# A change to a kernel

A Trainium2 kernel in raw Bass. Each change is traced through the code before it is run; then its result is given, and at the end why.

## The inputs

From the reference program:

~~~python
D_MODEL = 1024
BATCH = 1
SEQ = 512
DEPTH = 2
HEAD_DIM = 64
N_EVEN = (DEPTH + 1) // 2
N_ODD = DEPTH // 2
A_HEADS = D_MODEL // (4 * HEAD_DIM)
B_HEADS = D_MODEL // (2 * HEAD_DIM)
IDX_HEADS = 8
IDX_DIM = 64
TOPK_MAX = 256
C_HEADS = D_MODEL // HEAD_DIM
C_KV_HEADS = C_HEADS // 4
WINDOW = 128
FFN_HIDDEN = ((8 * D_MODEL // 3 + 255) // 256) * 256
Q_BLOCK = 128
NORM_EPS = 1e-6
EVEN_SIZES = (A_HEADS * 2 * HEAD_DIM,
              A_HEADS * 2 * HEAD_DIM,
              A_HEADS * 2 * HEAD_DIM,
              B_HEADS * HEAD_DIM,
              HEAD_DIM,
              HEAD_DIM,
              IDX_HEADS * IDX_DIM,
              IDX_DIM,
              IDX_HEADS)
EVEN_COLS = sum(EVEN_SIZES)
ODD_SIZES = (C_HEADS * HEAD_DIM, C_KV_HEADS * HEAD_DIM, C_KV_HEADS * HEAD_DIM)
ODD_COLS = sum(ODD_SIZES)
N_MIXERS = 2
N_A_LAYERS = (DEPTH + N_MIXERS - 1) // N_MIXERS
N_B_LAYERS = DEPTH // N_MIXERS
SSM_EXPAND = 2
D_INNER = SSM_EXPAND * D_MODEL
def setup_inputs(seed=0):
    out = dict(first_inputs(seed))
    for name, value in second_inputs(seed + 1).items():
        if name != "x":
            out[name + "_2"] = value
    return out
def setup_inputs(seed=0):
    import zlib
    import numpy as np
    out = dict(_drawn_inputs(seed))
    spreads = {}
    factors = {'norm_mix': 2.715,
     'norm_ffn': 4.725,
     'qn_a': 8.0,
     'kn_a': 8.0,
     'lam_q1': 5.867,
     'lam_k1': 8.0,
     'lam_q2': 5.776,
     'lam_k2': 8.0,
     'subln_a': 8.0,
     'qn_b': 8.0,
     'kn_b': 8.0,
     'qn_c': 8.0,
     'kn_c': 8.0,
     'sinks_c': 45.48,
     'cv_norm_2': 68.178,
     'cv_b_pw1_2': 162.968,
     'cv_dw_b_2': 200.0,
     'cv_ln_b_2': 114.229,
     'cv_b_pw2_2': 83.731,
     'ssm_norm_2': 5.618,
     'ssm_conv_b_2': 8.0,
     'ssm_d_2': 57.224,
     'ssm_gate_norm_2': 8.0,
     'cv_ln_g_2': 48.234,
     'ffn_norm_2': 6.909}
    for name, (base, spread) in spreads.items():
        noise = np.random.default_rng([zlib.crc32(name.encode()), seed]).standard_normal(out[name].shape)
        drawn = base * np.exp(spread * noise) if base else spread * noise
        out[name] = __import__('jax').numpy.asarray(drawn.astype(out[name].dtype))
    for name, factor in factors.items():
        out[name] = (out[name] * factor).astype(out[name].dtype)
    return out
~~~

## The kernel

This version passes the check below. Parts that the changes do not touch are left out, as marked.

~~~python
import math
from contextlib import ExitStack
import concourse.bass as bass
from concourse import mybir
ALU = mybir.AluOpType
ACT = mybir.ActivationFunctionType
AX_X = mybir.AxisListType.X
F32 = mybir.dt.float32
F32R = mybir.dt.float32r
P = 128
S = 512
NT = S // P
D = 1024
DC = D // P
HD = 64
F = 2816
FC = F // P
SLOT_W = 256
SLOT_K = 8
A_HEADS, B_HEADS, I_HEADS, C_HEADS, KV_HEADS = 4, 8, 8, 16, 4
# ... lines 21 to 27 left out
PE_TAPS = [9, 9, 9, 9, 9, 10, 14, 15]
# ... lines 29 to 33 left out
N_EVEN, N_ODD, N_SSM, N_CV = 12, 7, 21, 8
# ... lines 35 to 40 left out
    at, out = 0, {}
# ... lines 42 to 46 left out
SLOT = slot_bases(8)
ROWS = {}
def stack_rows():
    at = 0
# ... lines 51 to 54 left out
    at = 128
# ... lines 56 to 62 left out
    at = 256
# ... lines 64 to 68 left out
stack_rows()
# ... lines 70 to 79 stand in the diff
    order = [("n0", 0, 1), ("even", 13, 13), ("n1", 0, 1), ("n2", 0, 1), ("n3", 0, 1),
# ... lines 81 to 90 left out
def build(nc, t, out, sublayers=8):
    with ExitStack() as ctx:
        def sem(name):
            return ctx.enter_context(nc.semaphore(name))
        base = [(nc.sbuf_base + 63) // 64 * 64]
        def place(name, shape, dt=F32, offset=None):
            nbytes = 4
            for n in shape[1:]:
                nbytes *= n
            if offset is None:
                offset = base[0]
                base[0] += (nbytes + 31) // 32 * 32
            return nc.alloc_sbuf_tensor_at(name, shape, dt, offset=offset)
# ... lines 104 to 114 left out
        ones = place("ones", [P, P])
# ... lines 116 to 118 left out
        after = place("after", [P, P])
        dist_off = base[0]
        dist = place("dist", [P, S])
# ... lines 122 to 124 left out
        mod = place("mod", [P, 96])
        cond = place("cond", [P, DC])
# ... lines 127 to 136 left out
        root = [place(f"root{j}", [P, S]) for j in range(2)]
# ... lines 138 to 146 left out
        def in_big(name, shape, kb, dt=F32):
            nbytes = 4
            for n in shape[1:]:
                nbytes *= n
            assert kb * KB + nbytes <= big_size, name
            return place(name, shape, dt, offset=big + int(kb * KB))
# ... lines 153 to 155 left out
        lam_prod = in_big("lam_prod", [1, 2, HD], 21)
# ... lines 157 to 164 stand in the diff
        iq = in_big("iq", [P, 4, S], 24)
# ... lines 166 to 171 left out
        dist_sel = in_big("dist_sel", [P, 3, S], 62)
        neg_logit = [in_big(f"neg_logit{j}", [P, S], 68 + 2 * j) for j in range(2)]
# ... lines 174 to 181 stand in the diff
        eps_col = {1e-6: place("eps6", [P, 1]), 1e-5: place("eps5", [P, 1])}
# ... lines 183 to 219 left out
        bank = [ctx.enter_context(nc.psum_tensor(f"bank{j}", [P, S], F32)) for j in range(8)]
# ... lines 221 to 225 left out
# ... lines 226 to 235 stand in the diff
# ... lines 236 to 242 left out
        x_sq_summed = sem("x_sq_summed")
        root_done = sem("root_done")
        rinv_ready = sem("rinv_ready")
        rinv_spread = sem("rinv_spread")
        h_scaled = sem("h_scaled")
        h_shifted = sem("h_shifted")
        h_rounded = sem("h_rounded")
        h_ready = sem("h_ready")
        gains_ready = sem("gains_ready")
# ... lines 252 to 270 left out
        idx_summed = sem("idx_summed")
# ... lines 272 to 346 left out
        O_UNITS = NT * C_HEADS // 2
# ... lines 348 to 381 left out
        SQ_BASE, ROOT_BASE = square_counts(n_sub)
# ... lines 383 to 392 left out
# ... lines 393 to 403 stand in the diff
        LATE = {5: 0, 7: 1}
        SPREAD = {0: 0, 1: 1, 2: 2, 3: 3, 4: 4, 6: 5, 8: 6}
        NORM_EPS = {0: 1e-6, 1: 1e-6, 2: 1e-6, 3: 1e-6}
# ... lines 407 to 425 left out
        def _(sp):
# ... lines 427 to 461 left out
            def load_slot(n, parts):
                if n >= 2:
                    sp.wait_ge(w_split, 2 * (n - 1))
                for at, src in parts:
                    sp.dma_start(w_raw[n % 2][:, 0:src.shape[0] // P, at:at + src.shape[1]],
                                 src.rearrange("(k p) m -> p k m", p=P)).then_inc(w_full[n % 2], 16)
            def load_ada(g):
# ... lines 469 to 507 stand in the diff
                        g, k0 = divmod(j, 3)
                        nk = 8 if k0 < 2 else FC - 16
                        sp.wait_ge(w_split, i * 12 + 2 * (n0 + j - 1))
# ... lines 511 to 515 left out
            even = [[(0, we[:, BK:BK + HD]), (64, we[:, BK:BK + HD]), (128, we[:, IK:IK + HD]), (192, we[:, IK:IK + HD])],
# ... lines 517 to 535 stand in the diff
# ... lines 536 to 631 left out
        def _(pool):
            step = [0]
            def then(ins):
                step[0] += 1
                ins.then_inc(consts, 1)
                pool.wait_ge(consts, step[0])
# ... lines 638 to 640 left out
            then(pool.memset(ones[:], 1.0))
# ... lines 642 to 647 stand in the diff
            then(pool.iota(dist_win[:], pattern=[[-1, 2 * P]], base=P, channel_multiplier=1, allow_small_or_imprecise_dtypes=True))
            then(pool.affine_select(out=upto[:], in_=upto[:], compare_op=ALU.is_ge, fill=0.0, base=0,
# ... lines 650 to 970 left out
        def _(pe):
            freed = [None] * 8
            def take(b, by, count):
                if freed[b] is not None:
                    pe.wait_ge(*freed[b])
                freed[b] = (by, count)
                return bank[b]
# ... lines 978 to 1018 left out
            def norm_sums(nn):
                take(4, root_done, ROOT_BASE[f"n{nn}"] + 1)
                pe.wait_ge(x_sq_added, 6 * nn + 6)
                if nn in LATE:
                    pe.matmul(bank[4][:], ones[:], tmp[0][:], start=True, stop=False)
                    pe.wait_ge(x_squared, DC * nn + DC)
                    pe.matmul(bank[4][:], ones[:], sq[1][:], start=False, stop=True).then_inc(x_sq_summed, 1)
                    return
                pe.wait_ge(x_squared, DC * nn + DC)
                for i in range(NT):
                    tok = slice(P * i, P * i + P)
                    pe.matmul(bank[4][:, i:i + 1], tmp[0][:, tok], ones[:, 0:1], start=True, stop=False)
                    ins = pe.matmul(bank[4][:, i:i + 1], sq[1][:, tok], ones[:, 0:1], start=False, stop=True)
                ins.then_inc(x_sq_summed, 1)
            def spread(nn):
                pe.wait_ge(rinv_ready, ROOT_BASE[f"n{nn}"] + 1)
                take(4, h_scaled, H_BASE[nn] + DC)
                for i in range(NT):
                    ins = pe.matmul(bank[4][:, P * i:P * i + P], norm_col[:, i:i + 1].to_broadcast([P, P]), ident[:],
                                    start=True, stop=True)
                ins.then_inc(rinv_spread, 1)
            def h_chunk(nh):
                def wait(k):
                    if nh in LATE:
                        pe.wait_ge(xg_ready, DC * LATE[nh] + k + 1)
# ... lines 1044 to 1060 stand in the diff
            pe.transpose(bank[5][:, 0:n], rows[0:n, 0, :], ident[0:n, 0:n]).then_inc(rows_t, 1)
            freed[5] = (cols_ready, 1)
            for c in range(DC):
                take(c % 4, x_ready, c + 1)
                for i in range(NT):
# ... lines 1066 to 1075 stand in the diff
                for s in range(1, NSTACK):
# ... lines 1077 to 1141 left out
            def swiglu(f, nh, then_norm):
# ... lines 1143 to 1152 left out
                def gate_up(i):
                    for j, (by, c0) in enumerate((gate_freed, (gated, m0 + AHEAD))):
# ... lines 1155 to 1177 stand in the diff
                def down_step(i, waits):
                    for g in range(2):
                        m = 2 * i + g
                        if waits:
# ... lines 1182 to 1184 left out
                        for k0 in range(3):
# ... lines 1186 to 1188 left out
                            slot_cm(i * 6 + (n0 + j), (n0 + j) % 2, lambda k: a_hi[:, k, :], lambda k: a_lo[:, k, :],
                                    [bank[2 * g], bank[2 * g + 1]], nk=8 if k0 < 2 else FC - 16, k0=8 * k0,
                                    first=k0 == 0, last=k0 == 2)
                down_step(0, False)
                down_step(1, True)
                norm_sums(then_norm)
# ... lines 1195 to 1201 stand in the diff
                U = len(units)
                hw = S * nyb // heads
# ... lines 1204 to 1234 left out
                def tile_back(k):
                    pe.wait_ge(y_scaled, u0["y"] + k + 1)
# ... lines 1237 to 1241 left out
# ... lines 1242 to 1249 stand in the diff
                        do_values(step - 3)
# ... lines 1251 to 1260 stand in the diff
# ... lines 1261 to 1263 left out
# ... lines 1264 to 1270 stand in the diff
# ... lines 1271 to 1273 left out
# ... lines 1274 to 1295 stand in the diff
            if n_sub > 1:
                swiglu(0, 1, follows(2))
            if n_sub > 2:
                odd_pe(pe, take, slot_cm, half_cm, slot_tok, h_chunk)
                out_project(SLOT["out1"], 24, lambda k: oy_hi[:, k, :], lambda k: oy_lo[:, k, :],
                            before=lambda k: pe.wait_ge(o_ylow, 4 * k + 4), then_norm=follows(3))
# ... lines 1302 to 1477 left out
        def _(act):
            chain = [0]
            def link(ins):
                chain[0] += 1
                ins.then_inc(act_chain, 1)
                act.wait_ge(act_chain, chain[0])
# ... lines 1484 to 1500 left out
            def norm_squares(nn, c0=0, c1=DC):
                for c in range(c0, c1):
                    act.wait_ge(x_ready, XR[nn] + c + 1)
                    if c >= 3:
                        act.wait_ge(x_sq_added, 6 * nn + c - 2)
                    act.activation(sq[c % 2][:] if c else tmp[0][:], x_cm[:, c, :], ACT.Square).then_inc(x_squared, 1)
# ... lines 1507 to 1525 left out
            def rms(name, summed, width, eps):
                act.wait_ge(*summed)
                r = ROOT_BASE[name]
                in_cols = name[0] == "n" and int(name[1]) in SPREAD
# ... lines 1530 to 1536 stand in the diff
                    act.wait_ge(h_scaled, H_BASE[nn] + c + 1)
                    shift = mod[:, SHIFT_COL[nn] + c:SHIFT_COL[nn] + c + 1] if nn < 4 else 0.0
                    act.activation(h_hi[:, c, :], stage[c % 4][:], ACT.Identity, bias=shift).then_inc(h_rounded, 1)
            def project(parts, base_slot, sq0, root0, qk0, dests, after_slot=None):
# ... lines 1541 to 1549 left out
                for s, part in enumerate(parts):
# ... lines 1551 to 1578 left out
                    if after_slot is not None:
# ... lines 1580 to 1586 stand in the diff
                for step in range(U + 8):
                    if step < U:
# ... lines 1589 to 1604 left out
                    if 2 <= step < U + 2:
# ... lines 1606 to 1609 left out
                        if T >= 2:
# ... lines 1611 to 1616 stand in the diff
                            if kind == "diff":
                                act.wait_ge(pv_done, u0["t"] + (k + 1) * hpl)
# ... lines 1619 to 1663 left out
            def round_slots(base, n):
# ... lines 1665 to 1677 stand in the diff
                    act.activation(ik[:], bank[1][:], ACT.Copy).then_inc(plain_copied, 1)
                elif s == 1:
                    v = bank[2 + m][:].rearrange("p (i w) -> p i w", i=2)
                    act.activation(bv[:, 2 * m:2 * m + 2, :], v[:, :, 0:HD], ACT.Copy)
                    act.activation(iw[:, 2 * m:2 * m + 2, :], v[:, :, HD:HD + I_HEADS], ACT.Copy,
                                   scale=I_HEADS ** -0.5).then_inc(plain_copied, 1)
                elif s in (2, 3):
                    c = 2 * (s - 2) + m
                    act.activation(iq[:, c, :], bank[(2 * s + m) % 4][:], ACT.Copy).then_inc(plain_copied, 1)
                else:
# ... lines 1688 to 1695 stand in the diff
                if not 4 <= s < 10:
                    return
                for v in range(4 * (s - 4), 4 * (s - 4) + 4):
                    i, h = idx_units[v]
                    act.wait_ge(idx_summed, v + 1)
# ... lines 1701 to 1705 left out
# ... lines 1706 to 1713 stand in the diff
# ... lines 1714 to 1980 left out
        def _(dve):
            chain = [0]
            def link(ins):
# ... lines 1984 to 1993 stand in the diff
                r = ROOT_BASE[name] + job
                dve.wait_ge(root_done, r + 1)
                dve.reciprocal(root[r % 2][:], root[r % 2][:]).then_inc(rinv_ready, 1)
                dve.wait_ge(rinv_ready, r + 1)
# ... lines 1998 to 2025 left out
            def final_norm():
                ri = rinv_cols(8)
                for c in range(DC):
# ... lines 2029 to 2032 left out
                    if c >= 2:
# ... lines 2034 to 2054 stand in the diff
                dve.wait_ge(rinv_ready, r + 1)
                dve.scalar_tensor_tensor(out=dst, in0=bank[b][:], scalar=g, in1=root[r % 2][:], op0=ALU.mult, op1=ALU.mult
                                         ).then_inc(qk_normed, 1)
            def add_squares(nn, c0, c1):
                for c in range(max(c0, 1), min(c1, DC - 1)):
                    dve.wait_ge(x_squared, DC * nn + c + 1)
                    if c >= 2:
                        dve.wait_ge(x_sq_added, 6 * nn + c - 1)
                    dve.tensor_tensor(tmp[0][:], tmp[0][:], sq[c % 2][:], ALU.add).then_inc(x_sq_added, 1)
# ... lines 2064 to 2081 left out
            def swiglu(f, gate, nn=None):
# ... lines 2083 to 2086 left out
                def gate_up(i):
                    if nn in LATE:
                        for q in range(2):
                            dve.wait_ge(w_used, i * 4 + (2 * n0 + q + 1))
                            dve.wait_ge(gated, i * 2 + (m0 + q + AHEAD - 1))
                            dve.tensor_tensor(sq[q][:], bank[q][:], ri[:], ALU.mult).then_inc(g_scaled, 1)
                        for q in range(2):
                            dve.wait_ge(silu_done, i * 2 + (m0 + q + 1))
                            dve.tensor_tensor(sq[q][:], sq[q][:], ri[:], ALU.mult).then_inc(s_scaled, 1)
                    for q in range(2):
                        dve.wait_ge(w_used, i * 4 + (2 * n0 + 2 + q + 1))
                        if nn in LATE:
                            dve.wait_ge(s_scaled, i * 2 + (l0 + q + 1))
                        else:
                            dve.wait_ge(silu_done, i * 2 + (m0 + q + 1))
                        dve.wait_ge(a_ready, i * 2 + (m0 + AHEAD))
                        dve.tensor_tensor(tmp[q][:], sq[q][:], bank[2 + q][:], ALU.mult).then_inc(gated, 1)
                    for q in range(2):
                        dve.wait_ge(a_rounded, i * 2 + (m0 + q + 1))
# ... lines 2106 to 2136 stand in the diff
                    if m >= 1:
                        add_squares(then_norm, 2 * m - 2, 2 * m)
                    for q in range(2):
# ... lines 2140 to 2143 left out
                        else:
                            dve.scalar_tensor_tensor(out=x_cm[:, c, :], in0=bank[c % 4][:], scalar=mod[:, gate + c:gate + c + 1],
                                                     in1=x_cm[:, c, :], op0=ALU.mult, op1=ALU.add).then_inc(x_ready, 1)
# ... lines 2147 to 2150 left out
            dve.wait_ge(rows_t, 1)
# ... lines 2152 to 2161 stand in the diff
            link(ins)
            def later_params():
# ... lines 2164 to 2176 left out
                    dve.tensor_copy(cols[:, P * s:P * s + n], bank[5][:, P * (s - 1):P * (s - 1) + n]).then_inc(cols_ready, 1)
# ... lines 2178 to 2185 stand in the diff
            make_gain(0, 8, "norm_mix", 0).then_inc(gains_ready, 1)
            norm(0)
            dve.wait_ge(h_ready, DC)
            link(dve.tensor_scalar(tmp[0][:, 0:P], dist[:, S - P:S], BIG / 10, SCORE_MASKED, ALU.is_ge, ALU.mult))
            idx_units = [(i, h) for i in range(1, NT) for h in range(I_HEADS)]
# ... lines 2191 to 2234 left out
            for s in range(N_EVEN):
# ... lines 2236 to 2244 stand in the diff
                    index_add(s)
# ... lines 2246 to 2252 stand in the diff
                slope = [2.0 ** (-8.0 * (h + 1) / heads) for h in range(heads)]
                for step in range(U + 8):
                    if step < U:
                        i, h = units[step]
                        w = width(i)
                        for m in range(npair):
# ... lines 2259 to 2269 left out
                            if kind == "win":
                                link(dve.tensor_reduce(lc, neg, AX_X, ALU.min))
# ... lines 2272 to 2280 stand in the diff
                        w = width(i)
                        dve.wait_ge(exp_done, u0["s"] + 2 * u + 2)
# ... lines 2283 to 2291 left out
                    for k in range(L):
# ... lines 2293 to 2330 left out
                        if step == (k + 1) * hpl + 6:
                            dve.wait_ge(y_rounded, Y + 1)
                            c0 = chunk0 + 4 * (k % nyb)
                            dve.tensor_tensor(h_lo[:, c0:c0 + 4, P * i:P * i + P],
                                              y_wide_buf[Y % 2][:].rearrange("p (c q) -> p c q", q=P),
                                              h_hi[:, c0:c0 + 4, P * i:P * i + P].bitcast(F32), ALU.subtract
# ... lines 2337 to 2349 stand in the diff
# ... lines 2350 to 2400 left out
~~~

## The check

Each version is built for the chip and then run in the instruction-level simulator with its race detector on. The run must end, and the outputs must be finite and agree with the reference within bounds. A version can fail by a data race, a semaphore race, a deadlock, NaN or inf, wrong values, a read of memory that it has not written, or a refusal by the build. The simulator fills memory that was never written with NaN and refuses most reads of bytes that still belong to an earlier tile.

## Change 1, to the kernel above

~~~diff
--- before.py
+++ after.py
@@ -70,10 +70,9 @@
 NSTACK = 5
 N_FIRST_LOADS = 10
 N_LATER_LOADS = 16
-ADA_FIRST, ADA_PROJ, ADA_EVEN, ADA_ALL = 8, 21, 30, 48
-ADA_PER_STEP = 2
+ADA_BLOCKS, ADA_FIRST, ADA_PROJ = 24, 4, 10
 ADA_RING = 6
-N_CONSTS = 15
+N_CONSTS = 20
 AHEAD = 2
 STACK_ROWS = [ROWS["rows0"], ROWS["rows1"], ROWS["rows2"], 128, (TAPS - 16) * DC]
 def square_counts(sublayers):
@@ -157,8 +156,9 @@
         lam_sum = in_big("lam_sum", [1, 2], 22)
         lam_exp = in_big("lam_exp", [1, 2], 22.5)
         lam_val = in_big("lam_val", [1, 1], 23)
-        ada_w = [in_big(f"ada_w{j}", [P, 4, SLOT_W], 46 + 4 * j if j < 2 else 72 + 4 * (j - 2)) for j in range(ADA_RING)]
-        ada_acc = [in_big(f"ada_acc{j}", [P, SLOT_W], 54 + j) for j in range(2)]
+        ada_at = [46, 50, 72, 76, 80, 84, 24, 28]
+        ada_w = [in_big(f"ada_w{j}", [P, 4, SLOT_W], ada_at[j]) for j in range(ADA_RING + 2)]
+        ada_row = in_big("ada_row", [P, 2 * SLOT_W], 54)
         aq = in_big("aq", [P, 4, S], 0)
         ak = in_big("ak", [P, 4, S], 8)
         bq = in_big("bq", [P, 4, S], 16)
@@ -174,8 +174,7 @@
         prob = [in_big(f"prob{j}", [P, S], 72 + 2 * j) for j in range(4)]
         prob_t = [in_big(f"prob_t{j}", [P, S], 80 + 2 * j) for j in range(2)]
         y_tok = [in_big(f"y_tok{j}", [P, S], 84 + 2 * j) for j in range(2)]
-        ada_piece = [root[j // 2][:, SLOT_W * (j % 2):SLOT_W * (j % 2) + SLOT_W] for j in range(4)]
-        ada_sum = [dist[:, 0:SLOT_W], dist[:, SLOT_W:2 * SLOT_W]]
+        ada_pick = place("ada_pick", [P, 1])
         spare = place("spare", [P, 1])
         norm_col = place("norm_col", [P, NT])
         stage = tmp + sq
@@ -226,10 +225,11 @@
         w_split = sem("w_split")
         w_used = sem("w_used")
         consts = sem("consts")
-        ada_full = [sem(f"ada_full{j}") for j in range(ADA_RING)]
-        ada_dve = sem("ada_dve")
-        ada_piece_in = [sem(f"ada_piece_in{j}") for j in range(4)]
+        ada_full = [sem(f"ada_full{j}") for j in range(ADA_RING + 2)]
+        ada_used = sem("ada_used")
+        ada_copied = sem("ada_copied")
         ada_col = sem("ada_col")
+        ada_added = sem("ada_added")
         rows_t = sem("rows_t")
         cols_ready = sem("cols_ready")
         cond_ready = sem("cond_ready")
@@ -393,11 +393,15 @@
         def col_range(name, j, n):
             r = ROWS[name] + j
             return cols[:, r:r + n]
+        idx_units = [(i, h) for i in range(1, NT) for h in range(I_HEADS)]
         def ada_half(g, half):
-            hg = 2 * g + half
-            if g >= ADA_PROJ:
-                return half, 2 * ADA_PROJ // ADA_RING + g - ADA_PROJ
-            return hg % ADA_RING, hg // ADA_RING
+            if g < 2 * ADA_PROJ:
+                return (2 * g + half) % ADA_RING, (2 * g + half) // ADA_RING
+            late = 2 * g + half - 4 * ADA_PROJ
+            if late % 4 < 2:
+                before = len([q for q in range(4 * ADA_PROJ) if q % ADA_RING == late % 4])
+                return late % 4, before + late // 4
+            return ADA_RING + late % 4 - 2, late // 4
         def h_made():
             return H_BASE[8]
         H_BASE = {0: 0, 1: 8, 2: 16, 3: 24, 4: 32, 6: 40, "ln": 48, 8: 56}
@@ -469,39 +473,27 @@
                 l, c0 = divmod(g * SLOT_W, 6 * D)
                 for half in range(2):
                     buf, _ = ada_half(g, half)
-                    if g >= ADA_PROJ:
-                        last = g - 1 if g > ADA_PROJ else ADA_PROJ - ADA_RING // 2
-                        sp.wait_ge(ada_dve, 8 * last + 4 * half + 4)
-                    elif g >= ADA_RING // 2:
-                        sp.wait_ge(ada_dve, 8 * (g - 3) + 4 * half + 4)
+                    late = 2 * g + half - 4 * ADA_PROJ
+                    if late >= 4:
+                        sp.wait_ge(ada_used, 2 * g + half - 4 + 1)
+                    elif late >= 2:
+                        sp.wait_ge(idx_summed, len(idx_units))
+                    elif late >= 0:
+                        sp.wait_ge(ada_used, max(q for q in range(4 * ADA_PROJ) if q % ADA_RING == late) + 1)
+                    elif 2 * g + half >= ADA_RING:
+                        sp.wait_ge(ada_used, 2 * g + half - ADA_RING + 1)
                     src = t["ada_w"][l, 512 * half:512 * half + 512, c0:c0 + SLOT_W]
                     sp.dma_start(ada_w[buf][:], src.rearrange("(k p) m -> p k m", p=P)).then_inc(ada_full[buf], 16)
             def load_swiglu(f):
                 wg, wu, wd = FFN_W[f]
                 n0 = SLOT[f"gu{f}"]
-                def pieces(i, j):
-                    first = SLOT_W * (ADA_EVEN - ADA_ALL // 2 - 2 * ADA_PER_STEP)
-                    for q in range(8 * j, 8 * j + 8):
-                        t_, k = divmod(q, 8)
-                        sp.wait_ge(ada_dve, i * 16 + (8 * ADA_EVEN - 32 - 3 + q))
-                        src = t["ada_w"][1, P * k:P * k + P, bass.ds(i * (ADA_PER_STEP * SLOT_W) + (first + SLOT_W * t_), SLOT_W)]
-                        sp.dma_start(ada_piece[q % 4], src).then_inc(ada_piece_in[q % 4], 16)
-                def gate_up(i, with_ada):
+                def gate_up(i):
                     for j, w in enumerate((wg, wu)):
                         sp.wait_ge(w_split, i * 4 + 2 * (n0 + j - 1))
                         sp.dma_start(w_raw[(n0 + j) % 2][:], w.rearrange("(k p) m -> p k m", p=P)[
                             :, :, bass.ds(i * SLOT_W, SLOT_W)]).then_inc(w_full[(n0 + j) % 2], 16)
-                        if with_ada:
-                            pieces(i, j)
-                if f == 0:
-                    for i in range(2):
-                        gate_up(i, False)
-                    sp.wait_ge(h_ready, H_BASE[1] + DC)
-                    with sp.Fori(2, FC // 2) as i:
-                        gate_up(i, True)
-                else:
-                    with sp.Fori(0, FC // 2) as i:
-                        gate_up(i, False)
+                with sp.Fori(0, FC // 2) as i:
+                    gate_up(i)
                 n0 = SLOT[f"down{f}"]
                 with sp.Fori(0, 2) as i:
                     for j in range(6):
@@ -517,19 +509,19 @@
                     [(0, we[:, BV:BV + HD]), (64, we[:, IW:IW + I_HEADS])]]
             for c0 in (IQ, BQ, AQ, AK, AV):
                 even += [[(0, we[:, c0 + 256 * j:c0 + 256 * j + 256])] for j in range(2)]
-            for g in range(3):
+            for g in range(5):
                 load_ada(g)
             for n in range(2):
                 load_slot(n, even[n])
-            for g in range(3, ADA_FIRST):
+            for g in range(5, 2 * ADA_FIRST):
                 load_ada(g)
             even += [[(0, t["w_out"][0][:, 256 * m:256 * m + 256])] for m in range(4)]
             for n in range(N_EVEN):
                 load_slot(n + 2, even[n + 2])
                 if n == 0:
                     later_loads()
-                load_ada(ADA_FIRST + n)
-            for g in range(ADA_PROJ - 1, ADA_EVEN):
+                load_ada(2 * ADA_FIRST + n)
+            for g in range(2 * ADA_PROJ, 2 * ADA_BLOCKS):
                 load_ada(g)
             for m in range(2, 4):
                 load_slot(SLOT["out0"] + m, even[SLOT["out0"] + m])
@@ -642,6 +634,9 @@
             then(pool.memset(head_ones[:], 0.0))
             then(pool.memset(head_ones[0:HD, 0:HD], 1.0))
             then(pool.memset(head_ones[HD:P, HD:P], 1.0))
+            then(pool.memset(ada_pick[:], 0.0))
+            for j in range(4):
+                then(pool.memset(ada_pick[32 * j:32 * j + 1, :], 1.0))
             then(pool.memset(upto[:], 1.0))
             then(pool.memset(after[:], 1.0))
             then(pool.iota(dist[:], pattern=[[-1, S]], base=S - P, channel_multiplier=1, allow_small_or_imprecise_dtypes=True))
@@ -1044,17 +1039,28 @@
                     else:
                         pe.wait_ge(h_ready, H_BASE[nh] + k + 1)
                 return wait
-            ada_at = [0]
-            def ada_sums(upto_group):
-                for g in range(ada_at[0], upto_group):
-                    if g == 8:
-                        pe.wait_ge(gains_ready, 1)
-                    pe.wait_ge(ada_dve, 8 * g + 8)
-                    for j in range(2):
-                        ins = pe.matmul(bank[7][:, 2 * g + j:2 * g + j + 1], ada_acc[g % 2][:, P * j:P * j + P], ones[:, 0:1],
-                                        start=True, stop=True)
-                    ins.then_inc(ada_col, 1)
-                ada_at[0] = max(ada_at[0], upto_group)
+            def ada_rows(g, half):
+                buf, uses = ada_half(g, half)
+                if g % 2 == 0 and half == 0:
+                    take(7, ada_copied, g // 2 + 1)
+                    if g >= 2:
+                        pe.wait_ge(ada_added, g // 2)
+                pe.wait_ge(ada_full[buf], 16 * (uses + 1))
+                at = SLOT_W * (g % 2)
+                for j in range(4):
+                    ins = pe.matmul(bank[7][32 * j:32 * j + 32, at:at + SLOT_W],
+                                    cond[:, 4 * half + j:4 * half + j + 1].to_broadcast([P, 32]), ada_w[buf][:, j, :],
+                                    start=half == 0, stop=half == 1)
+                ins.then_inc(ada_used, 1)
+            def ada_columns(b):
+                pe.wait_ge(ada_copied, b + 1)
+                for j in range(4):
+                    ins = pe.matmul(bank[7][:, j:j + 1], ada_row[:, P * j:P * j + P], ada_pick[:], start=True, stop=True)
+                ins.then_inc(ada_col, 1)
+            def ada_block(b):
+                for g in (2 * b, 2 * b + 1):
+                    for half in range(2):
+                        ada_rows(g, half)
             pe.wait_ge(consts, 2)
             pe.wait_ge(params_in, 16 * N_FIRST_LOADS)
             n = STACK_ROWS[0]
@@ -1066,10 +1072,14 @@
                     ins = pe.transpose(bank[c % 4][:, P * i:P * i + P], x_tok[:, i, P * c:P * c + P], ident[:])
                 ins.then_inc(x_t, 1)
             pe.wait_ge(consts, N_CONSTS)
-            ada_sums(ADA_FIRST - 1)
-            norm_sums(0)
-            ada_sums(ADA_FIRST)
-            spread(0)
+            pe.wait_ge(cond_ready, 1)
+            for b in range(ADA_FIRST):
+                if b == 2:
+                    norm_sums(0)
+                ada_block(b)
+                if b == 2:
+                    spread(0)
+                ada_columns(b)
             def later_rows():
                 pe.wait_ge(params_later, 16 * N_LATER_LOADS)
                 take(5, cols_ready, NSTACK)
@@ -1155,23 +1165,8 @@
                         pe.wait_ge(by, i * 2 + c0)
                         slot_cm(i * 2 + (n0 + j), (n0 + j) % 2, lambda k: h_hi[:, k, :], lambda k: h_lo[:, k, :],
                                 [bank[2 * j], bank[2 * j + 1]])
-                def late_ada_sums(i):
-                    for t_ in range(ADA_PER_STEP):
-                        pe.wait_ge(ada_dve, i * 16 + (8 * ADA_EVEN - 16 + 8 * t_ + 8))
-                        for j in range(2):
-                            at = 2 * ADA_EVEN - 4 + 2 * t_ + j
-                            ins = pe.matmul(bank[7][:, bass.ds(i * 4 + at, 1)], ada_sum[t_][:, P * j:P * j + P], ones[:, 0:1],
-                                            start=True, stop=True)
-                        ins.then_inc(ada_col, 1)
-                if f == 0:
-                    take(7, gains_ready, 3)
-                    with pe.Fori(1, FC // 2 - 1) as i:
-                        gate_up(i)
-                        late_ada_sums(i)
-                    gate_up(FC // 2 - 1)
-                else:
-                    with pe.Fori(1, FC // 2) as i:
-                        gate_up(i)
+                with pe.Fori(1, FC // 2) as i:
+                    gate_up(i)
                 pe.wait_ge(silu_done, m0 + FC)
                 n0 = SLOT[f"down{f}"]
                 x0 = DC * (2 * f + 2)
@@ -1195,7 +1190,7 @@
                 spread(then_norm)
                 for b in range(4):
                     freed[b] = (x_ready, x0 + 5 + b)
-            def attention(name, scores, blocks, values, npair, nyb, u0, heads, waits=(), ring=3, back=7, ada=None):
+            def attention(name, scores, blocks, values, npair, nyb, u0, heads, waits=(), ring=3, back=7, ada_step=None):
                 for w in waits:
                     pe.wait_ge(*w)
                 units = [(i, h) for i in range(NT) for h in range(heads)]
@@ -1242,8 +1237,6 @@
                 for step in range(U + 3):
                     if step < U:
                         do_scores(step)
-                    if ada is not None and step >= 6:
-                        ada_sums(min(ada + (step - 6) // 2, ADA_EVEN))
                     if 2 <= step < U + 2:
                         do_turn(step - 2)
                     if step >= 3:
@@ -1251,10 +1244,10 @@
                         while done_rows < NT * nyb and (done_rows + 1) * (heads // nyb) <= step - 3 - 1:
                             tile_back(done_rows)
                             done_rows += 1
+                    ada_step(step)
                 while done_rows < NT * nyb:
                     tile_back(done_rows)
                     done_rows += 1
-            idx_units = [(i, h) for i in range(1, NT) for h in range(I_HEADS)]
             def index_scores(v):
                 i, h = idx_units[v]
                 b = 5 + v % 2
@@ -1264,7 +1257,10 @@
                 pe.matmul(bank[b][:, 0:w], iq[lo:lo + HD, h // 2, P * i:P * i + P], ik[lo:lo + HD, 0:w],
                           start=True, stop=True).then_inc(idx_summed, 1)
             def after_even(s):
-                ada_sums(ADA_FIRST + s)
+                if s % 2 == 1:
+                    ada_block(ADA_FIRST + s // 2)
+                elif s >= 2:
+                    ada_columns(ADA_FIRST + s // 2 - 1)
                 if s == 2:
                     later_rows()
                 if 4 <= s < 10:
@@ -1274,22 +1270,31 @@
             EVEN_PARTS = [("qk", "plain"), ("tok", 72), ("plain", "plain"), ("plain", "plain"), ("qk", "qk"), ("qk", "qk"),
                           ("qk", "qk"), ("qk", "qk"), ("qk", "qk"), ("qk", "qk"), ("tok", 256), ("tok", 256)]
             project(EVEN_PARTS, 0, 0, SQ_BASE["even"], ROOT_BASE["even"], 0, 0, after_even)
-            ada_sums(ADA_PROJ)
+            ada_columns(ADA_PROJ - 1)
+            def ada_late(k):
+                b, part = divmod(k, 3)
+                if b < ADA_BLOCKS - ADA_PROJ:
+                    b += ADA_PROJ
+                    if part < 2:
+                        for half in range(2):
+                            ada_rows(2 * b + part, half)
+                    else:
+                        ada_columns(b)
             def diff_scores(i, h, m, d):
                 lo = HD * m
                 pe.matmul(d[:, 0:P * (i + 1)], aq[lo:lo + HD, h, P * i:P * i + P], ak[lo:lo + HD, h, 0:P * (i + 1)],
                           start=True, stop=True).then_inc(s_summed, 1)
             attention("diff", diff_scores, lambda i: list(range(i + 1)), lambda j, h: av[:, j, P * h:P * h + P], 2, 1,
                       dict(s=0, mix=0, e=0, t=0, y=0), A_HEADS, [(qk_normed, 13), (plain_copied, 11)],
-                      ring=2, back=2)
+                      ring=2, back=2, ada_step=lambda step: ada_late(step))
             def dsa_scores(i, h, m, d):
                 lo = HD * (h % 2)
                 pe.matmul(d[:, 0:P * (i + 1)], bq[lo:lo + HD, h // 2, P * i:P * i + P], bk[lo:lo + HD, 0:P * (i + 1)],
                           start=True, stop=True).then_inc(s_summed, 1)
             attention("dsa", dsa_scores, lambda i: list(range(i + 1)), lambda j, h: bv[:, j, :], 1, 1,
-                      dict(s=32, mix=32, e=32, t=16, y=4), B_HEADS, ring=2, back=2, ada=ADA_PROJ)
-            ada_sums(ADA_EVEN)
-            freed[7] = (gains_ready, 2)
+                      dict(s=32, mix=32, e=32, t=16, y=4), B_HEADS, ring=2, back=2,
+                      ada_step=lambda step: ada_late(19 + step))
+            freed[7] = (ada_added, ADA_BLOCKS)
             follows = lambda k: k if n_sub > k else 8
             out_project(SLOT["out0"], 8, lambda k: h_hi[:, k, :], lambda k: h_lo[:, k, :],
                         before=lambda k: pe.wait_ge(y_ready, 8), then_norm=follows(1))
@@ -1530,7 +1535,8 @@
                 act.activation(norm_col[:] if in_cols else root[r % 2][:], bank[4][:, 0:NT] if in_cols else bank[4][:], ACT.Sqrt, bias=eps_col[eps][:], scale=1.0 / width
                                ).then_inc(root_done, 1)
             def norm(nn):
-                rms(f"n{nn}", (x_sq_summed, nn + 1), D, NORM_EPS.get(nn, 1e-5))
+                if nn:
+                    rms(f"n{nn}", (x_sq_summed, nn + 1), D, NORM_EPS.get(nn, 1e-5))
                 if nn == 8 or nn in LATE:
                     return
                 for c in range(DC):
@@ -1580,7 +1586,7 @@
                         after_slot(s)
                 while pending:
                     head_root()
-            def attention(npair, nyb, u0, heads, chunk0, width, kind, back=7):
+            def attention(npair, nyb, u0, heads, chunk0, width, kind, back=7, ada_step=None):
                 hpl = heads // nyb
                 units = [(i, h) for i in range(NT) for h in range(heads)]
                 U, L = len(units), NT * nyb
@@ -1611,6 +1617,8 @@
                             act.wait_ge(pv_done, T - 1)
                         act.activation(prob_t[T % 2][:, 0:width(i)], bank[3 + T % 2][:, 0:width(i)], ACT.Copy
                                        ).then_inc(pt_copied, 1)
+                    if step < U + 3:
+                        ada_step(step)
                     for k in range(L):
                         Y = u0["y"] + k
                         if step == (k + 1) * hpl + 3:
@@ -1665,13 +1673,18 @@
                 for j in range(n):
                     for m in range(2):
                         round_half(base + j + 2, m)
+            def ada_copy(b):
+                act.wait_ge(ada_used, 4 * b + 4)
+                act.wait_ge(ada_col, b)
+                act.activation(ada_row[:], bank[7][:], ACT.Copy).then_inc(ada_copied, 1)
             act.wait_ge(cols_ready, 1)
             act.activation(cond[:], col_range("c", 0, DC), ACT.Silu).then_inc(cond_ready, 1)
             for c in range(DC):
                 act.wait_ge(x_t, c + 1)
                 act.activation(x_cm[:, c, :], bank[c % 4][:], ACT.Copy).then_inc(x_ready, 1)
+            norm_squares(0)
+            rms("n0", (x_sq_summed, 1), D, NORM_EPS[0])
             round_slots(-2, 2)
-            norm_squares(0)
             norm(0)
             def even_dest(s, m):
                 if s == 0:
@@ -1688,8 +1701,9 @@
                     v = bank[(2 * s + m) % 4][:].rearrange("p (i w) -> p i w", i=2)
                     act.activation(av[:, 2 * m:2 * m + 2, 256 * (s - 10):256 * (s - 10) + 256], v, ACT.Copy
                                    ).then_inc(plain_copied, 1)
-            idx_units = [(i, h) for i in range(1, NT) for h in range(I_HEADS)]
             def index_relu(s):
+                if s % 2 == 1:
+                    ada_copy(ADA_FIRST + s // 2)
                 if s == 2:
                     act.wait_ge(lam_s, 2)
                     act.activation(lam_exp[:], lam_sum[:], ACT.Exp).then_inc(lam_s, 1)
@@ -1706,8 +1720,13 @@
             EVEN = [("qk", "plain"), ("tok",), ("plain", "plain"), ("plain", "plain")] + [("qk", "qk")] * 6 + [("tok",), ("tok",)]
             project(EVEN, 0, SQ_BASE["even"], ROOT_BASE["even"], 0, even_dest, index_relu)
             act.wait_ge(w_used, 2 * N_EVEN)
-            attention(2, 1, dict(s=0, t=0, y=0), A_HEADS, 0, lambda i: P * (i + 1), "diff", back=2)
-            attention(1, 1, dict(s=32, t=16, y=4), B_HEADS, 4, lambda i: P * (i + 1), "dsa", back=2)
+            def ada_late(k):
+                b, part = divmod(k, 3)
+                if part == 2 and b < ADA_BLOCKS - ADA_PROJ:
+                    ada_copy(ADA_PROJ + b)
+            attention(2, 1, dict(s=0, t=0, y=0), A_HEADS, 0, lambda i: P * (i + 1), "diff", back=2, ada_step=lambda step: ada_late(step))
+            attention(1, 1, dict(s=32, t=16, y=4), B_HEADS, 4, lambda i: P * (i + 1), "dsa", back=2,
+                      ada_step=lambda step: ada_late(19 + step))
             follows = lambda k: k if n_sub > k else 8
             round_and_square(SLOT["out0"], 1, follows(1))
             if n_sub > 1:
@@ -1984,10 +2003,12 @@
                 chain[0] += 1
                 ins.then_inc(dve_chain, 1)
                 dve.wait_ge(dve_chain, chain[0])
+            def rinv_recip(nn):
+                dve.wait_ge(root_done, ROOT_BASE[f"n{nn}"] + 1)
+                dve.reciprocal(norm_col[:], norm_col[:]).then_inc(rinv_ready, 1)
             def rinv_cols(nn):
-                r = ROOT_BASE[f"n{nn}"]
-                dve.wait_ge(root_done, r + 1)
-                dve.reciprocal(norm_col[:], norm_col[:]).then_inc(rinv_ready, 1)
+                if nn:
+                    rinv_recip(nn)
                 dve.wait_ge(rinv_spread, SPREAD[nn] + 1)
                 return bank[4]
             def rinv(name, job=0):
@@ -2034,21 +2055,14 @@
                         out_copy(c - 2)
                 out_copy(DC - 2)
                 out_copy(DC - 1)
-            def ada_group(g, k0=0, k1=8):
-                acc, at = ada_acc[g % 2], 8 * g
-                if g >= 2 and k0 == 0:
-                    dve.wait_ge(ada_col, g - 1)
-                for k in range(k0, k1):
-                    buf, uses = ada_half(g, k // 4)
-                    w = ada_w[buf][:, k % 4, :]
-                    if k % 4 == 0:
-                        dve.wait_ge(ada_full[buf], 16 * (uses + 1))
-                    if k == 0:
-                        dve.tensor_scalar(acc[:], w, cond[:, 0:1], None, ALU.mult).then_inc(ada_dve, 1)
-                    else:
-                        dve.wait_ge(ada_dve, at + k)
-                        dve.scalar_tensor_tensor(out=acc[:], in0=w, scalar=cond[:, k:k + 1], in1=acc[:],
-                                                 op0=ALU.mult, op1=ALU.add).then_inc(ada_dve, 1)
+            def ada_copy(b):
+                dve.wait_ge(ada_used, 4 * b + 4)
+                dve.wait_ge(ada_col, b)
+                dve.tensor_copy(ada_row[:], bank[7][:]).then_inc(ada_copied, 1)
+            def ada_add(b):
+                dve.wait_ge(ada_col, b + 1)
+                dve.tensor_tensor(mod[:, 4 * b:4 * b + 4], bank[7][:, 0:4], col_range("ada_b", 4 * b, 4), ALU.add
+                                  ).then_inc(ada_added, 1)
             def qk_norm(j, r, b, g, dst):
                 dve.wait_ge(root_done, r + 1)
                 dve.reciprocal(root[r % 2][:], root[r % 2][:]).then_inc(rinv_ready, 1)
@@ -2106,31 +2120,8 @@
                         hi = a_hi[:, bass.ds(i * 2 + q, 1), :].bitcast(F32)
                         dve.tensor_tensor(a_lo[:, bass.ds(i * 2 + q, 1), :], tmp[q][:].unsqueeze(1), hi, ALU.subtract
                                           ).then_inc(a_ready, 1)
-                def late_ada(i):
-                    for q in range(8 * ADA_PER_STEP):
-                        t_, k = divmod(q, 8)
-                        dve.wait_ge(ada_piece_in[q % 4], i * 64 + 16 * (q // 4 + 1))
-                        if k == 0:
-                            dve.wait_ge(ada_col, i * ADA_PER_STEP + (ADA_EVEN - ADA_PER_STEP + t_ + 1))
-                            dve.tensor_scalar(ada_sum[t_], ada_piece[q % 4], cond[:, 0:1], None, ALU.mult).then_inc(ada_dve, 1)
-                        else:
-                            dve.wait_ge(ada_dve, i * 16 + (8 * ADA_EVEN + q))
-                            dve.scalar_tensor_tensor(out=ada_sum[t_], in0=ada_piece[q % 4], scalar=cond[:, k:k + 1], in1=ada_sum[t_],
-                                                     op0=ALU.mult, op1=ALU.add).then_inc(ada_dve, 1)
-                if f == 0:
-                    with dve.Fori(0, FC // 2 - 2) as i:
-                        gate_up(i)
-                        late_ada(i)
-                    with dve.Fori(FC // 2 - 2, FC // 2) as i:
-                        gate_up(i)
-                    dve.wait_ge(ada_col, ADA_ALL)
-                    c1 = 2 * ADA_EVEN
-                    link(dve.tensor_tensor(mod[:, c1:96], bank[7][:, c1:96], col_range("ada_b", c1, 96 - c1), ALU.add))
-                    make_gain(2, 48 + 8, "norm_mix", 8)
-                    make_gain(3, 48 + 32, "norm_ffn", 8).then_inc(gains_ready, 1)
-                else:
-                    with dve.Fori(0, FC // 2) as i:
-                        gate_up(i)
+                with dve.Fori(0, FC // 2) as i:
+                    gate_up(i)
                 n0 = SLOT[f"down{f}"]
                 then_norm = 2 * f + 2
                 for m in range(4):
@@ -2152,10 +2143,12 @@
             dve.tensor_copy(cols[:, 0:n], bank[5][:, 0:n]).then_inc(cols_ready, 1)
             dve.wait_ge(cols_ready, 1)
             dve.wait_ge(cond_ready, 1)
-            for g in range(ADA_FIRST):
-                ada_group(g)
-                if 1 <= g < DC - 1:
-                    add_squares(0, g, g + 1)
+            add_squares(0, 1, DC - 1)
+            for b in range(ADA_FIRST):
+                if b == 2:
+                    rinv_recip(0)
+                ada_copy(b)
+                ada_add(b)
             for j in range(6):
                 ins = dve.tensor_scalar(qk_gain[:, j:j + 1], col("qk_gain", j), -(HD ** -0.5) if j % 2 == 0 else 1.0, None,
                                         ALU.mult)
@@ -2178,8 +2171,7 @@
                 dve.wait_ge(cols_ready, NSTACK)
                 dve.tensor_scalar(subln_col[:], col("subln"), 1.0 - LAM_INIT, None, ALU.mult)
                 link(dve.tensor_scalar(neg_sink[:], sink_row[:], -1.0, None, ALU.mult))
-            dve.wait_ge(ada_col, 8)
-            link(dve.tensor_tensor(mod[:, 0:16], bank[7][:, 0:16], col_range("ada_b", 0, 16), ALU.add))
+            dve.wait_ge(ada_added, ADA_FIRST)
             def make_gain(nn, scale0, name, j):
                 return dve.scalar_tensor_tensor(out=gain[:, nn, :], in0=mod[:, scale0:scale0 + 8], scalar=1.0,
                                                 in1=col_range(name, j, 8), op0=ALU.add, op1=ALU.mult)
@@ -2236,9 +2228,8 @@
                 pending += even_slot(s)
                 if s > 0:
                     flush_qk(1 if 4 <= s < 10 else 0)
-                ada_group(ADA_FIRST + s)
-                if s == N_EVEN - 1:
-                    ada_group(ADA_PROJ - 1)
+                if s >= 2 and s % 2 == 0:
+                    ada_add(ADA_FIRST + s // 2 - 1)
                 if s == 2:
                     later_params()
                 if 4 <= s < 10:
@@ -2246,7 +2237,12 @@
                 if 6 <= s < 12:
                     i = (s - 6) // 2 + 1
                     take_top(i, 8 * (s % 2), 8 * (s % 2) + 8)
-            def attention(npair, nyb, u0, heads, chunk0, width, dist_of, kind, ring=3):
+            ada_add(ADA_PROJ - 1)
+            def ada_late(k):
+                b, part = divmod(k, 3)
+                if part == 0 and 1 <= b <= ADA_BLOCKS - ADA_PROJ:
+                    ada_add(ADA_PROJ + b - 1)
+            def attention(npair, nyb, u0, heads, chunk0, width, dist_of, kind, ring=3, ada_step=None):
                 hpl = heads // nyb
                 units = [(i, h) for i in range(NT) for h in range(heads)]
                 U, L = len(units), NT * nyb
@@ -2272,9 +2268,8 @@
                                 dve.tensor_tensor(lc, lc, neg_sink[:, h:h + 1], ALU.min).then_inc(s_least, 1)
                             else:
                                 dve.tensor_reduce(lc, neg, AX_X, ALU.min).then_inc(s_least, 1)
-                    if kind == "dsa" and 4 <= step < 4 + 2 * (ADA_EVEN - ADA_PROJ):
-                        half = (step - 4) % 2
-                        ada_group(ADA_PROJ + (step - 4) // 2, 4 * half, 4 * half + 4)
+                    if step < U + 3:
+                        ada_step(step)
                     if npair == 2 and 1 <= step < U + 1:
                         u = step - 1
                         i, h = units[u]
@@ -2337,13 +2332,15 @@
                                               ).then_inc(y_ready, 1)
             causal = lambda i: P * (i + 1)
             attention(2, 1, dict(s=0, t=0, y=0), A_HEADS, 0, causal, lambda i: dist[:, S - P * (i + 1):S], "diff",
-                      ring=2)
+                      ring=2, ada_step=lambda step: ada_late(step))
             attention(1, 1, dict(s=32, t=16, y=4), B_HEADS, 4, causal,
-                      lambda i: dist_sel[:, i - 1, 0:P * (i + 1)] if i else dist[:, S - P:S], "dsa", ring=2)
-            dve.wait_ge(ada_col, ADA_EVEN)
-            c1 = 2 * ADA_EVEN
-            link(dve.tensor_tensor(mod[:, 16:c1], bank[7][:, 16:c1], col_range("ada_b", 16, c1 - 16), ALU.add))
-            make_gain(1, 32, "norm_ffn", 0).then_inc(gains_ready, 1)
+                      lambda i: dist_sel[:, i - 1, 0:P * (i + 1)] if i else dist[:, S - P:S], "dsa", ring=2,
+                      ada_step=lambda step: ada_late(19 + step))
+            dve.wait_ge(ada_added, ADA_BLOCKS)
+            make_gain(1, 32, "norm_ffn", 0)
+            make_gain(2, 48 + 8, "norm_mix", 8)
+            make_gain(3, 48 + 32, "norm_ffn", 8).then_inc(gains_ready, 1)
+            dve.wait_ge(gains_ready, 2)
             x_add(8, lambda c: mod[:, 16 + c:17 + c], 1, last_slots=lambda m: SLOT["out0"] + m)
             if n_sub > 1:
                 norm(1)
~~~

### Trace

1. Hunks in order.
- Constants: `ADA_BLOCKS, ADA_FIRST, ADA_PROJ = 24, 4, 10`; `N_CONSTS` 15 to 20.
- SBUF: `ada_w` becomes eight 4 KiB buffers, the last two at 24 and 28; `ada_row` at 54; `ada_pick`; the pieces in `root` and `dist` go.
- Semaphores: `ada_used`, `ada_copied`, `ada_added`, eight `ada_full`.
- `ada_half`, `load_ada` and SP order: ring of six, then ring of four.
- Pool: five memsets.
- PE: `ada_rows`, `ada_columns` and `ada_block` on bank 7; preamble, `after_even` and attention calls; swiglu loop simplified.
- ACT: `ada_copy`, n0's `rms` moved earlier, attention calls.
- DVE: `rinv_recip`, `ada_copy`, `ada_add`, attention calls, gains moved.

2. Arithmetic. Group g has 256 columns; a block has two groups. Half 0 writes quadrant j with cond chunk j, half 1 adds chunk 4+j. `ada_columns` multiplies `ada_row[:, P*j:P*j+P]` by `ada_pick`, which is one at partitions 0, 32, 64, 96, so four quadrant partials are summed into column j. `mod[:, 4 * b:4 * b + 4]` with b up to 23 fills 96 columns. Every chunk 0 to 7 appears once.

3. Does `start=half == 0` destroy a partial? The Trainium skill's PSUM page says a first matmul clears written-bits over the whole bank times the written quadrant. For g odd, half 0 clears bits of columns 0 to 255 too, but that group is already closed and its data stays. Half 1 touches only columns 256 to 511, whose bits half 0 set. The four quadrants are separate regions. Sums are intact.

4. Operands. K is 128, M is 32, output starts at 0/32/64/96, which the Trainium skill's TensorE page lists as column tiles. The broadcast stationary operand has the form that `spread` already uses with `norm_col`. ACT and DVE read PSUM and write fp32 SBUF. Pool writes SBUF only, and chains 1+4 memsets: 15+5 is 20.

5. Bank 7 order. Rows of block b wait `ada_copied` b through `take`, and `ada_added` b. Copy b waits `ada_used` 4b+4 and `ada_col` b, so `ada_row` is free of columns b-1. Columns b wait `ada_copied` b+1. Add b waits `ada_col` b+1. One party at a time is on the bank. `ada_copied` is incremented by DVE for b<4, then by ACT; copy 4 on ACT needs `ada_used` 20, which needs `ada_copied` 4, so the handover is ordered.

6. Preamble deadlock? DVE runs `add_squares` first, needing ACT `norm_squares(0)`, which needs only x. ACT then sits in `rms` until `x_sq_summed`. PE does blocks 0 and 1 with DVE copies alone, then `norm_sums(0)`, block 2, and `spread(0)`. DVE at b==2 does `rinv_recip(0)` from ACT's root, then copy 2. PE's block 2 needs `ada_added` 2, already given. ACT, sitting in `rms`, is not needed by copies 0 and 1. `norm_col` goes ACT, DVE, PE by `root_done` and `rinv_ready`. `rinv_cols(0)` and ACT `norm(0)` do not repeat the work.

7. SP in that time. g=3 half 0 waits `ada_used` 1; g=4 half 1 waits 4. Blocks 0 and 1 need g 0 to 3, all before `load_slot`. Slots 0 and 1 have no wait. g=7 half 1 waits 10, inside block 2. `rms` needs no slot. No circle.

8. Projection. At s=1 PE runs block 4, g 8 and 9; g=9 follows `load_slot(3)`, which waits `w_split` 4, slots 0 and 1, used by then. At s=11 block 9 needs g=19, after `load_slot(13)` waiting for 24, slots 0 to 11. g=19 half 1 waits `ada_used` 34, block 8 at s=9. ACT `ada_copy(4)` sits before the early return of `index_relu`, and copies reach block 9 at s=11. DVE adds 4 to 8 at s=2 to 10, then 9. PE columns match. `after_even(s)` puts the ada work before the index scores, the order ACT and DVE use.

9. Does `ada_add(4)` at s=2 read bias columns not yet written, since it stands ahead of `later_params()`? `col_range("ada_b", ...)` is one contiguous run, and the old code read its first 16 columns after stack 0 alone. The stack layout is left out; a run of 96 starting there would sit in the first 128 rows. Nothing printed contradicts that, though the line that settles it is unseen.

10. Late ring. late 0 waits `ada_used` 37 (q=36), late 1 waits 38; buffers 0 and 1 each had seven uses (0 to 36, 1 to 37), so `uses` is 7 and the full wait is 128. late 2 and 3 use the two new buffers over `iq`, 24 to 32, after `idx_summed` 24, which is 3*8 matmuls, the last readers of `iq`. late 4 waits for four halves earlier to be used. late 55 is g=47. Buffers 0 and 1 were the late buffers before too. Whether left-out lines place another tile at 24 to 32 is not visible; printed ones do not.

11. Attention schedule. Diff gives 16+3 steps, k 0 to 18; dsa gives 35, k 19 to 53. Fourteen blocks need k 0 to 41, and the last add is at k=42. ACT and DVE use `step < U + 3`, the same k. At k=0 PE rows need `ada_added` 10, given by `ada_add(9)`. At k=2 PE columns wait on ACT's copy at its step 2, which needs PE rows of steps 0 and 1 plus scores and turn 0, both issued earlier in PE step 2. At k=3 PE rows wait on DVE's add at step 3, which needs columns of PE step 2 and scores 3, issued before.

12. The boundary k=18: PE rows wait for DVE's step 18, whose add needs columns at k=17. ACT's copy at 17 needs turn 15, made in PE step 17. A tail row, k=L-2 of diff, is turned back at PE step 16; its middle twin at step 8 already had to get `y_scaled` before scores 9, so the offset is no later than the same DVE step. No cycle.

13. Is `ada_step(step)` called with None? The printed diff and dsa calls all pass a lambda. The odd layer on PE goes through `odd_pe`, which is not given `attention`; the "win" branch in DVE looks like a remnant. The odd code on ACT and DVE is left out, so this is residual doubt.

14. After attention. DVE waits `ada_added` 24, then makes gains 1 to 3 and waits `gains_ready` 2. The count now tops at 2; the printed waits on 3 (`take(7, gains_ready, 3)`) are removed. `freed[7]` is `(ada_added, 24)`, reachable. `norm`'s own waits are partly unseen. Swiglu 0 now takes the loop swiglu 1 used, with SP, PE and DVE all making 11 trips and no `ada_piece_in` left waiting.

15. Space: 32 bytes of `ada_pick`; semaphore count was 6+1+4+1, now 8+4, equal.

16. Weighing: no printed line shows a failure. The riskiest access is the late load into the `iq` bytes, closed by `sp.wait_ge(idx_summed, len(idx_units))` and then by `ada_used`. The remaining risk lies in left-out layout, calls and waits. The forecast is a pass.

Verdict before the run: it passes the check (chance of passing: 80 in 100).

### Result

The version failed with a data race.

~~~text
RaceCondition: Single-core race (core 0)
READ(gain_68) without proper synchronization with prior op WRITE(gain_68) which is DVE instruction #25, but this READ is only synchronized with DVE instructions through #24.
Prior Instruction I-15225 : DVE TensorScalarPtr wait:S[ada_added]>=4 out=[dt.float32@gain_68_set:[[32, 128], [1, 8]]] in=[dt.float32@mod_66_set+8:[[96, 128], [1, 8]], 1, dt.float32@cols_65_set+96:[[640, 128], [1, 8]]] op0=AluOpType.add reverse0=False op1=AluOpType.mult reverse1=False apply_transpose=False is_tensor_scalar_addr=False is_scalar_tensor_tensor=True is_tensor_tensor_scan=False negate_second_output=False  update:S[gains_ready]++1
Current Instruction I-15227 : DVE TensorScalarPtr wait:S[rinv_spread]>=1 out=[dt.float32@tmp0_76_set:[[512, 128], [1, 512]]] in=[dt.float32@x_cm_49_set:[[4096, 128], [1, 512]], dt.float32@gain_68_set:[[32, 128], [1, 1]], dt.float32@bank4_set:[[512, 128], [1, 512]]] op0=AluOpType.mult reverse0=False op1=AluOpType.mult reverse1=False apply_transpose=False is_tensor_scalar_addr=False is_scalar_tensor_tensor=True is_tensor_tensor_scan=False negate_second_output=False  update:S[h_scaled]++1
~~~

## Trying a fix

The message says that instruction I-15227 (DVE) reads `gain` while only synchronized with DVE through #24, and that the write is I-15225, DVE #25. The write is `make_gain(0, 8, "norm_mix", 0)`; the read is the first scaling in `norm(0)`, which waits `rinv_spread` 1. Before the change `rinv_cols(0)` issued its reciprocal after `make_gain`, so `rinv_ready`, then PE's `spread(0)`, then `rinv_spread` also covered the gain. Change 1 moved that reciprocal into `rinv_recip(0)` at `b == 2`, ahead of the gain; `if nn:` in `rinv_cols` removes the later one. `rinv_spread` can now arrive before the gain is written. A repair can supply a DVE wait on the gain's own increment before `norm(0)`, which keeps the early reciprocal. Gains 1 to 3 already have `dve.wait_ge(gains_ready, 2)`.

~~~diff
--- before.py
+++ after.py
@@ -2177,4 +2177,5 @@
                                                 in1=col_range(name, j, 8), op0=ALU.add, op1=ALU.mult)
             make_gain(0, 8, "norm_mix", 0).then_inc(gains_ready, 1)
+            dve.wait_ge(gains_ready, 1)
             norm(0)
             dve.wait_ge(h_ready, DC)
~~~

`gains_ready` reaches 1 when the gain write completes, so every later DVE read of `gain[:, 0, :]` follows it. The producer stands directly ahead and depends on nothing after the wait, so no deadlock arises. The increment to 2 is issued by the same engine after this wait, so the count is not ambiguous. No space or total changes. The remaining risk is a second fault in the late ring over `iq` or in bank 7's left-out users, hidden by the early stop. Chance of passing: 80 in 100.

The patched version passed the check.

The run confirms that the added wait removes the reported race and the check found no second fault behind it; the patched version was not run on a chip. It cures the fault and keeps the early reciprocal and the rest of the change. That `norm(0)` calls `rinv_cols(0)` rests on left-out lines.

## Why change 1 failed

The rule comes from the message and from the Trainium skill's VectorE page: a same-engine read-after-write needs a semaphore or equivalent ordering. Before the change the spread's answer gave the gain write that ordering in passing, although no printed DVE line waited for the gain itself.

A chip would likely be harmed (not run): the VectorE page measured stale reads when a `[P,1]` statistic is the very next op's scalar operand. The lost reciprocal was also the intervening op.

The trace in hindsight. Step 6 went wrong. It noted "`rinv_cols(0)` and ACT `norm(0)` do not repeat the work" and checked only `norm_col`, without asking which writes lay between the reciprocal's new and old places. The same step says that `norm_squares(0)` "needs only x"; the printed code also waits for `x_sq_added` from `c >= 3` on, which DVE's `add_squares` supplies as it goes, so the slip makes no circle.

Step 14 checked the new `gains_ready` wait for gains 1 to 3 and never asked who waits for the first increment. The asymmetry was visible: the change adds a wait after the later gains and nothing after gain 0. Step 14 also miscounts the swiglu loops: `sp.Fori(0, FC // 2)` and `dve.Fori(0, FC // 2)` make 11 trips, but the printed `pe.Fori(1, FC // 2)` makes 10, and PE's step 0 is not in the printed lines.

Step 12's remark, "the offset is no later than the same DVE step", was inferred rather than shown, though no result contradicts it. The recounted values in steps 7, 8, 10 and 15 hold. Step 16's "no printed line shows a failure" is false, since the diff itself moves the reciprocal ahead of `make_gain` and adds no wait for the gain. It ranked the `iq` reuse as riskiest and missed this pair; the patched version passed with that reuse unchanged.

To carry over. When a change moves an instruction whose semaphore another engine answers, list every write between its new and old places on that engine, and check that each one's next reader still has a wait covering it. Program order alone does not make a same-engine read of earlier written bytes safe, whether they are read as a scalar operand or as a tensor.
